# A change to a kernel

A Trainium2 kernel in Tile for eight cores. Each change is traced through the code before it is run; then its result is given, and at the end why.

## The inputs

From the reference program:

~~~python
D_MODEL = 1024
BATCH = 1
SEQ = 256
DEPTH = 1
GRID_W = 64
N_DIFF_HEADS = 4
DIFF_HEAD_DIM = 64
DIFF_V_DIM = 2 * DIFF_HEAD_DIM
ROPE_THETA = 500000.0
ROPE_DIM = DIFF_HEAD_DIM // 4
Q_BLOCK = 128
N_NA_HEADS = 8
NA_HEAD_DIM = 64
NA_KR_MAX = 8
NA_KC = 16
A_QK_W = N_DIFF_HEADS * 2 * DIFF_HEAD_DIM
A_V_W = N_DIFF_HEADS * DIFF_V_DIM
B_W = N_NA_HEADS * NA_HEAD_DIM
IN_W = 2 * A_QK_W + A_V_W + 3 * B_W + 2 * D_MODEL
PEER_HEADS = 8
PEER_N_KEYS = 128
PEER_N_EXPERTS = PEER_N_KEYS * PEER_N_KEYS
PEER_QUERY_DIM = 256
PEER_TOPK = 16
PEER_TOKEN_BLOCK = 128
EPS = 1e-6
kernel_name = "hybrid_diffattn_natten_peer_block"
_drawn_inputs = setup_float32
def setup_float32(seed: int = 0) -> dict:
    key = jax.random.key(0)
    ks = jax.random.split(key, 20)
    f32 = jnp.float32
    nrm = lambda k, shape, scale: jax.random.normal(k, shape, f32) * scale
    return {
        "x": nrm(ks[0], (BATCH, SEQ, D_MODEL), 1.0),
        "w_in": nrm(ks[1], (DEPTH, D_MODEL, IN_W), D_MODEL ** -0.5),
        "w_proj_a": nrm(ks[2], (DEPTH, A_V_W, D_MODEL), A_V_W ** -0.5),
        "w_proj_b": nrm(ks[3], (DEPTH, B_W, D_MODEL), B_W ** -0.5),
        "w_out": nrm(ks[4], (DEPTH, D_MODEL, D_MODEL), D_MODEL ** -0.5),
        "norm_mix": 1.0 + nrm(ks[5], (DEPTH, D_MODEL), 0.02),
        "norm_ffn": 1.0 + nrm(ks[6], (DEPTH, D_MODEL), 0.02),
        "norm_final": 1.0 + nrm(ks[7], (D_MODEL,), 0.02),
        "lambda_q1": nrm(ks[8], (DEPTH, DIFF_HEAD_DIM), 0.1),
        "lambda_k1": nrm(ks[9], (DEPTH, DIFF_HEAD_DIM), 0.1),
        "lambda_q2": nrm(ks[10], (DEPTH, DIFF_HEAD_DIM), 0.1),
        "lambda_k2": nrm(ks[11], (DEPTH, DIFF_HEAD_DIM), 0.1),
        "diff_subln": 1.0 + nrm(ks[12], (DEPTH, DIFF_V_DIM), 0.02),
        "na_rpb": nrm(ks[13], (DEPTH, N_NA_HEADS, 2 * NA_KR_MAX - 1, 2 * NA_KC - 1), 0.1),
        "peer_w_query": nrm(ks[14], (DEPTH, D_MODEL, PEER_HEADS * PEER_QUERY_DIM), D_MODEL ** -0.5),
        "peer_sub_keys": nrm(ks[15], (DEPTH, PEER_HEADS, 2, PEER_N_KEYS, PEER_QUERY_DIM // 2), (PEER_QUERY_DIM // 2) ** -0.5),
        "peer_u": nrm(ks[16], (DEPTH, PEER_N_EXPERTS, D_MODEL), D_MODEL ** -0.5),
        "peer_v": nrm(ks[17], (DEPTH, PEER_N_EXPERTS, D_MODEL), 0.5),
    }
def setup_float32(seed=0):
    import zlib
    import numpy as np
    out = dict(_drawn_inputs(seed))
    spreads = {}
    factors = {'norm_final': 2.866, 'lambda_k1': 4.413, 'lambda_q2': 4.713}
    for name, (base, spread) in spreads.items():
        noise = np.random.default_rng([zlib.crc32(name.encode()), seed]).standard_normal(out[name].shape)
        drawn = base * np.exp(spread * noise) if base else spread * noise
        out[name] = __import__('jax').numpy.asarray(drawn.astype(out[name].dtype))
    for name, factor in factors.items():
        out[name] = (out[name] * factor).astype(out[name].dtype)
    return out
def setup_inputs():
    return {k: jnp.asarray(v).astype(jnp.bfloat16) for k, v in setup_float32(0).items()}
~~~

## The kernel

This version passes the check below. Parts that the changes do not touch are left out, as marked.

~~~python
import ml_dtypes
import numpy as np
import concourse.bass as bass
from concourse import mybir
BF = mybir.dt.bfloat16
F16 = mybir.dt.float16
F32 = mybir.dt.float32
I32 = mybir.dt.int32
U32 = mybir.dt.uint32
ACT = mybir.ActivationFunctionType
ALU = mybir.AluOpType
AX = mybir.AxisListType
ENG = mybir.EngineType
EPS = 1e-6
NEG = -1.0e30
LOWEST = -3.0e38
PE_TURNED = ((3, 0), (3, 1), (6, 0), (6, 1))
def input_shard_spec():
    s = ("core_a", "core_b", "hbm")
    return {"peer_u": (None, s, None), "peer_v": (None, s, None), "w_proj_b": (None, None, s)}
def _rope_tables():
    inv = 500000.0 ** (-np.arange(0, 16, 2, dtype=np.float64) / 16.0)
    tok = np.concatenate([np.arange(0, 256, 2), np.arange(1, 256, 2)])
    ang = tok[None, :].astype(np.float64) * inv[:, None]
    c = np.concatenate([np.cos(ang)] * 2).astype(np.float32)
    s = np.concatenate([np.sin(ang)] * 2).astype(np.float32)
    return np.stack([np.concatenate([-0.125 * c[:, h * 128:h * 128 + 128], c, -0.125 * s[:, h * 128:h * 128 + 128], s], axis=1)
                     for h in range(2)])
def _consts():
    p = np.arange(128)
    ident = np.eye(128)
    rot = np.zeros((128, 128))
    for m in (0, 64):
        for i in range(8):
            rot[m + 8 + i, m + i] = -1.0
            rot[m + i, m + 8 + i] = 1.0
    selo = np.zeros((128, 2, 32))
    for o in range(2):
        selo[p, o, o * 16 + p % 16] = 1.0
    perm = np.zeros((128, 32))
    perm[np.arange(32), np.arange(32) % 2 * 16 + np.arange(32) // 2] = 1.0
    hm128 = np.repeat((p[:, None] // 16 == np.arange(8)[None]).astype(float), 16, axis=1)
    sel16 = (p[:, None] % 16 == np.arange(16)[None]).astype(float)
    iota = np.tile(np.arange(128.0), (128, 1))
    psel = np.zeros((128, 2, 32))
    keep = np.zeros((128, 2, 32))
    for r in range(64):
        c = 63 - r
        psel[r, c % 2, c // 2] = -1.0
        cs = min(max(c - 8, 0), 48)
        kc = np.arange(64)
        keep[r] = ((kc >= cs) & (kc < cs + 16)).astype(float).reshape(32, 2).T
    out = np.where(keep > 0, 0.0, NEG)
    first = [ident, rot, psel.reshape(128, 64), keep.reshape(128, 64), out.reshape(128, 64)]
    rest = [selo.reshape(128, 64), sel16, perm, hm128, iota]
    return [np.concatenate(a, axis=1).astype(ml_dtypes.bfloat16) for a in (first, rest)]
def kernel(tc, ins, outs):
    nc = tc.nc
    out = outs[0]
    pid = nc.partition_id()
    head = pid // 2
    par = pid % 2
    groups = [list(range(8))]
    c1, c2 = _consts()
    cst_d = nc.inline_tensor(c1, name="k_consts")
    cst2_d = nc.inline_tensor(c2, name="k_consts2")
    rope_d = nc.inline_tensor(_rope_tables(), name="k_rope")
    blk_d = nc.inline_tensor(np.tile(np.eye(16, dtype=np.float32), (8, 8)), name="k_blk")
    with tc.tile_pool(name="big", bufs=1) as bigp, tc.tile_pool(name="e", bufs=1) as ep, \
         tc.tile_pool(name="a", bufs=1) as ap, \
         tc.psum_pool(name="ps", bufs=4) as pp, tc.psum_pool(name="pt", bufs=3) as pt, \
         tc.psum_pool(name="ph", bufs=1) as ph, \
         tc.tile_pool(name="dr", bufs=1, space=bass.MemoryType.DRAM) as dp, \
         nc.allow_low_precision("bf16 matmul operands"), \
         nc.allow_non_contiguous_dma("weight slices"), \
         tc.manual_schedule(engines={ENG.PE, ENG.DVE, ENG.Activation, ENG.Pool, ENG.SP}):
        V, S, G = nc.vector, nc.scalar, nc.gpsimd
        def T(shape, dt=F32, name=None):
            return ap.tile(shape, dt, name=name)
        spot = {"early": 0, "late": 0}
        def _place(kind, shape, dt, name):
            size = int(np.prod(shape[1:])) * (2 if dt == BF else 4)
            at = spot[kind]
            spot[kind] += -(-size // 64) * 64
            return ep.tile(shape, dt, name=name, offset=at)
        def E(shape, dt=F32, name=None):
            return _place("early", shape, dt, name)
        def L(shape, dt=F32, name=None):
            size = int(np.prod(shape[1:])) * (2 if dt == BF else 4)
            at = spot["late"]
            spot["late"] += size
            assert spot["late"] <= 32768
            return bigp.tile(shape, dt, name=name, offset=at)
        def M(shape, dt, name, at):
            return ep.tile(shape, dt, name=name, offset=at)
        def PS(dt=F32, shape=None):
            return pp.tile(shape or [128, 512], dt, name="ps", tag="ps")
        def PT(dt=F32, shape=None):
            return pt.tile(shape or [128, 512], dt, name="pt", tag="pt")
# ... lines 100 to 106 left out
        prec = [T([128, 1024], BF, "prec0"), T([128, 896], BF, "prec1a"), T([128, 128], BF, "prec1b")]
        fin = [T([128, 1024], BF, f"fin{n}") for n in range(2)]
        rall = T([128, 1], F32, "rall")
        cc_cm = tc.collective(replica_groups=groups, sems=15+1,
                              shared_outs=[t[:] for t in (yall, yallb, mrec, *x2, rsall, rmsg, *grec[0], *grec[1], *prec, *fin, rall)])
        cc = cc_cm.__enter__()
        s_y, s_m, s_x0, s_x1, s_r, s_e0, s_g0, s_g0b, s_g1, s_g1b, s_p0, s_p1, s_p2, s_f0, s_f1, s_yb = cc.sems
        bulk_ = []
        def after(d, first):
            tc.add_manual_dep(d.ins, first.ins.name,
                              mybir.DependencyInfo(mybir.DependencyClass.Sync, mybir.DependencyReason.DATA),
                              reason="keep the queue short")
        def bulk(out, in_, depth=2, behind=None):
            outs_, ins_ = (out, in_) if isinstance(out, list) else ([out], [in_])
            ds = [nc.sync.dma_start(out=o, in_=i) for o, i in zip(outs_, ins_)]
            if len(bulk_) >= depth:
                after(ds[0], bulk_[-depth])
            if behind is not None:
                after(ds[0], behind)
            d = ds[-1]
            bulk_.append(d)
        tick = T([128, 8], F32, "tick")
        def sent(n):
            return G.memset(tick[:, n:n + 1], 0.0)
        V.memset(tick[:], 0.0)
        S.activation(out=tick[:, 7:8], in_=tick[:, 7:8], func=ACT.Exp)
        xd = ins["x"][0].rearrange("(x j) d -> j x d", j=2)
        xs = [E([128, 1024], BF, f"xs{t}") for t in range(2)]
        nc.sync.dma_start(out=xs[0][:], in_=xd[0])
        nc.sync.dma_start(out=xs[1][:], in_=xd[1])
        cb = T([128, 448], BF, "cb")
        S.dma_start(out=cb[:], in_=cst_d[:, :])
# ... lines 139 to 147 left out
        S.dma_start(out=gro[8:9, :], in_=ins["diff_subln"][0:1, :])
        S.dma_start(out=gffn[:], in_=ins["norm_ffn"][0, :].rearrange("(p c) -> p c", c=8))
# ... lines 150 to 158 left out
        wg = E([128, 8, 256], BF, "wg")
        nc.sync.dma_start(out=wk_a[:], in_=win[:, :, bass.ds(head * 128 + 512, 128)])
        nc.sync.dma_start(out=wq_a[:], in_=win[:, :, bass.ds(head * 128, 128)])
        rope = E([128, 768], F32, "rope")
        V.memset(rope[:, 0:128], -0.125)
        V.memset(rope[:, 128:384], 1.0)
        V.memset(rope[:, 384:768], 0.0)
        for m in (0, 64):
            nc.sync.dma_start(out=rope[m:m + 16, :], in_=rope_d[bass.ds(par, 1), :, :].rearrange("a p f -> (a p) f"))
        nbias = E([64, 7, 64], BF, "nbias")
        rpw = bass.AP(ins["na_rpb"][:].tensor, 76, [[465, 8], [1, 64], [31, 7], [1, 64]])
        nc.sync.dma_start(out=nbias[:], in_=rpw[bass.ds(pid, 1)].rearrange("a p r k -> (a p) r k"))
        nc.sync.dma_start(out=wqk_b[:, :, 0:64], in_=win[:, :, bass.ds(pid * 64 + 1536, 64)])
        nc.sync.dma_start(out=wqk_b[:, :, 64:128], in_=win[:, :, bass.ds(pid * 64 + 2048, 64)])
        nc.sync.dma_start(out=wv[:, :, 0:128], in_=win[:, :, bass.ds(head * 128 + 1024, 128)])
        nc.sync.dma_start(out=wv[:, :, 128:192], in_=win[:, :, bass.ds(pid * 64 + 2560, 64)])
        nc.sync.dma_start(out=wg[:, :, 0:128], in_=win[:, :, bass.ds(pid * 128 + 3072, 128)])
        nc.sync.dma_start(out=wg[:, :, 128:256], in_=win[:, :, bass.ds(pid * 128 + 4096, 128)])
        wpa = T([128, 4, 128], BF, "wpa")
        nc.sync.dma_start(out=wpa[:], in_=ins["w_proj_a"][0].rearrange("(c p) n -> p c n", p=128)[:, :, bass.ds(pid * 128, 128)])
        wpb = T([128, 4, 128], BF, "wpb")
        nc.sync.dma_start(out=wpb[:], in_=ins["w_proj_b"][0].rearrange("(p c) n -> p c n", c=4))
        wo = T([128, 1024], BF, "wo")
        nc.sync.dma_start(out=wo[:], in_=ins["w_out"][0, bass.ds(pid * 128, 128), :])
        nc.sync.dma_start(out=cb2[:], in_=cst2_d[:, :])
        wq = T([128, 8, 256], BF, "wq")
        skn = E([128, 2, 128], BF, "skn")
        nc.sync.dma_start(out=skn[:], in_=ins["peer_sub_keys"][0, bass.ds(pid, 1)].rearrange("h q (k b) d -> (h q k) b d", b=2))
        uts = [bigp.tile([128, 2, 4, 128, 2], BF, name=f"ut{n}", offset=32768 + n * 4096) for n in range(8)]
        vts = [M([128, 2, 1024], BF, f"vt{n}", n * 4096) for n in range(8)]
# ... lines 189 to 191 left out
        def load_u(n, behind=None, ks=(0, 1), depth=2):
            if ks[0] == 0:
                us[n] = bigp.tile([128, 2, 1024], BF, name=f"us{n}", offset=n * 4096)
            if (n, ks[0]) in PE_TURNED:
                bulk(us[n][:, ks[0]:ks[-1] + 1], ins["peer_u"][0].rearrange("(i j) d -> j i d", j=128)[:, n * 2 + ks[0]:n * 2 + ks[-1] + 1, :],
                     behind=behind, depth=depth)
                return
            bulk([us[n][a * 32:a * 32 + 32, ks[0]:ks[-1] + 1].rearrange("p k (b f) -> p (k b) f", b=4) for a in range(4)],
                 [bass.AP(ud, (n * 2 + ks[0]) * 131072 + a * 256, [[1024, 32], [32768, len(ks) * 4], [1, 256]]) for a in range(4)],
                 behind=behind, depth=depth)
        def load_v(n, behind=None):
            bulk(vts[n][:], vd[:, n * 2:n * 2 + 2, :], behind=behind)
        def turn_u(n, ks=(0, 1)):
            for k in ks:
                if (n, k) in PE_TURNED:
                    tp = PS(BF, [128, 8, 128])
                    for c in range(8):
                        nc.tensor.transpose(tp[:, c, :], us[n][:, k].rearrange("p (d c) -> p c d", c=8)[:, c], ident)
                    S.copy(out=uts[n][:, k].rearrange("p c e two -> p (c e two)"), in_=tp[:].rearrange("p c e -> p (c e)"))
                    continue
                V.transpose(out=uts[n][:, k].rearrange("p c e two -> p (c e two)").bitcast(U32).rearrange("p (c b j) -> p c b j", c=4, b=4),
                            in_=us[n][:, k].bitcast(U32).rearrange("p (b i c) -> p c b i", b=4, c=4))
# ... lines 214 to 217 left out
        hn = ph.tile([128, 512], F32, name="hn")
        def keep_warm(n):
            for _ in range(n):
                nc.tensor.matmul(hn[:], lhsT=warm[:, 0:128], rhs=warm[:], start=True, stop=True)
        keep_warm(9)
        halfn = T([128, 32], F32, "halfn")
        G.memset(halfn[:], -0.5)
# ... lines 225 to 227 left out
        S.activation(out=junk[:], in_=xs[0][:], func=ACT.Square, scale=1.0 / 32, accum_out=ssx[:, 0:1])
        V.scalar_tensor_tensor(out=junk2[:, 0:512], in0=xs[1][:, 0:512], scalar=1.0 / 1024, in1=xs[1][:, 0:512],
                               op0=ALU.mult, op1=ALU.mult, accum_out=ssx[:, 1:2])
        S.activation(out=junk2[:, 512:1024], in_=xs[1][:, 512:1024], func=ACT.Square, scale=1.0 / 32, accum_out=ssx[:, 2:3])
        rsx = T([128, 2], F32, "rsx")
        for t in range(2):
            if t == 0:
                G.tensor_scalar(out=rsx[:, 0:1], in0=ssx[:, 0:1], scalar1=EPS, scalar2=None, op0=ALU.add)
            else:
                V.tensor_scalar(out=rsx[:, 1:2], in0=ssx[:, 1:2], scalar1=ssx[:, 2:3], scalar2=EPS, op0=ALU.add, op1=ALU.add)
            G.tensor_tensor(out=rsx[:, t:t + 1], in0=rsx[:, t:t + 1], in1=halfn[:, 0:1], op=ALU.pow)
# ... lines 239 to 259 left out
        for t in range(2):
            V.tensor_scalar(out=xn[t][:], in0=xs[t][:], scalar1=rsx[:, t:t + 1], scalar2=None, op0=ALU.mult)
            if t == 1:
                gm = T([128, 9], F32, "gm")
# ... lines 264 to 267 left out
        for t in range(2):
            for c in range(8):
                nc.tensor.transpose(tps[c // 2][:, c % 2, t * 128:(t + 1) * 128], xn[t][:, c * 128:(c + 1) * 128], ident)
        keep_warm(4)
        for c4 in range(4):
            tp = tps[c4]
            if c4 % 2 == 0:
                V.tensor_tensor(out=xnT[:, c4 * 2:c4 * 2 + 2, :], in0=tp[:],
                                in1=gm32[:, c4 * 2:c4 * 2 + 2].unsqueeze(2).to_broadcast([128, 2, 256]), op=ALU.mult)
            else:
                for c in range(2):
                    S.activation(out=xnT[:, c4 * 2 + c, :], in_=tp[:, c, :], func=ACT.Copy,
# ... lines 280 to 292 left out
        S.copy(out=qkT[:, 128:384], in_=kps[:, 0:256])
        V.tensor_tensor(out=t1[:, 128:384], in0=kps[:, 0:256], in1=rope[:, 128:384], op=ALU.mult)
        krp, qrp = PS(), PS()
        nc.tensor.matmul(krp[:, 0:256], lhsT=rot, rhs=qkT[:, 128:384], start=True, stop=True)
        S.copy(out=qkT[:, 0:128], in_=qps[:, 0:128])
        nq = PT(F32, [64, 256])
        nk = PT(F32, [64, 256])
        def na_proj(dst, h, cs):
            for c in cs:
                nc.tensor.matmul(dst[:], lhsT=wqk_b[:, c, h * 64:(h + 1) * 64], rhs=xnT[:, c, :],
                                 start=c == 0, stop=c == 7)
# ... lines 304 to 308 left out
        V.tensor_tensor(out=t2[:, 128:384], in0=krp[:, 0:256], in1=rope[:, 512:768], op=ALU.mult)
        V.tensor_tensor(out=t1[:, 0:128], in0=qps[:, 0:128], in1=rope[:, 0:128], op=ALU.mult)
        V.tensor_tensor(out=t2[:, 0:128], in0=qrp[:, 0:128], in1=rope[:, 384:512], op=ALU.mult)
        V.tensor_tensor(out=qkr[:], in0=t1[:], in1=t2[:], op=ALU.add)
        nqT = E([64, 256], BF, "nqT")
        S.mul(out=nqT[:], in_=nq[:], mul=-0.125)
# ... lines 315 to 323 left out
        V.tensor_reduce(out=mnd[:, 0:1], in_=sd[0][:, 0:256], axis=AX.X, op=ALU.min)
        V.tensor_reduce(out=mnd[:, 1:2], in_=sd[1][:, 0:256], axis=AX.X, op=ALU.min)
# ... lines 326 to 329 left out
        V.tensor_copy(out=nkT[:], in_=nk[:])
        V.tensor_reduce(out=ls[:], in_=prod[:], axis=AX.X, op=ALU.add)
        S.activation(out=ls[:], in_=ls[:], func=ACT.Exp)
# ... lines 333 to 340 left out
        def v_proj(t, cs=range(8)):
            for c in cs:
                nc.tensor.matmul(vps[t][:, 0:192], lhsT=xnT[:, c, t * 128:(t + 1) * 128],
                                 rhs=wv[:, c, :], start=c == 0, stop=c == 7)
# ... lines 345 to 350 left out
        V.reciprocal(out=rzd[:], in_=zd[:])
        for j in range(2):
            V.tensor_reduce(out=mnn[:, j:j + 1], in_=sn[:, j * 256:(j + 1) * 256], axis=AX.X, op=ALU.min)
        V.scalar_tensor_tensor(out=neglam[:], in0=ls[:, 1:2], scalar=-0.2, in1=ls[:, 0:1], op0=ALU.add, op1=ALU.subtract)
        cmix = T([128, 1], F32, "cmix")
        V.scalar_tensor_tensor(out=cmix[:], in0=zd[:, 0:1], scalar=neglam[:], in1=rzd[:, 1:2],
                               op0=ALU.mult, op1=ALU.mult)
        V.tensor_scalar(out=ed[:, 1, :], in0=ed[:, 1, :], scalar1=cmix[:], scalar2=None, op0=ALU.mult)
        edS = E([128, 2, 2, 128], BF, "edS")
        def turn_d(m):
            edT = PT(BF, [128, 2, 128])
            for t in range(2):
                nc.tensor.transpose(edT[:, t, :], ed[:, m, t * 128:(t + 1) * 128], ident)
            V.tensor_copy(out=edS[:, m], in_=edT[:])
# ... lines 365 to 380 left out
        V.tensor_copy(out=enS[:], in_=enT[:])
# ... lines 382 to 390 left out
        V.reciprocal(out=rzn[:], in_=zn[:])
        sso = T([128, 1], F32, "sso")
        S.activation(out=junk[:, 0:128], in_=op_[:, 0:128], func=ACT.Square, scale=rzd[:, 0:1], accum_out=sso[:])
        G.tensor_scalar(out=sso[:], in0=sso[:], scalar1=1.0 / 128, scalar2=EPS, op0=ALU.mult, op1=ALU.add)
        G.tensor_tensor(out=sso[:], in0=sso[:], in1=halfn[:, 0:1], op=ALU.pow)
        V.scalar_tensor_tensor(out=y[:, 128:256].rearrange("p (a b) -> p a b", a=2),
                               in0=opn[:, 0:128].rearrange("p (a b) -> p a b", a=2), scalar=0.5,
                               in1=rzn[:].unsqueeze(2).to_broadcast([128, 2, 64]), op0=ALU.mult, op1=ALU.mult)
        rz4 = T([128, 1], F32, "rz4")
        V.tensor_scalar(out=rz4[:], in0=rzd[:, 0:1], scalar1=0.4, scalar2=None, op0=ALU.mult)
        gps = PT()
        def gate(g, cs):
            for c in cs:
                nc.tensor.matmul(gps[:, g * 256:(g + 1) * 256], lhsT=wg[:, c, g * 128:(g + 1) * 128], rhs=xnT[:, c, :],
                                 start=c == 0, stop=c == 7)
# ... lines 406 to 410 left out
        V.tensor_copy(out=ymb[:], in_=yPb[:])
# ... lines 412 to 417 left out
        V.tensor_scalar(out=y[:, 0:128], in0=op_[:, 0:128], scalar1=sso[:], scalar2=rz4[:], op0=ALU.mult, op1=ALU.mult)
        yP = PS(BF, [128, 128])
        nc.tensor.transpose(yP[:], y[:, 0:128], ident)
        ym = T([128, 128], BF, "ym")
        S.activation(out=ym[:], in_=yP[:], func=ACT.Copy, scale=gm[:, 8:9])
        inc = cc.remote_dma_broadcast_einops(yall[:], ym[:], remote_sem=s_y, repeat="R p f -> S p R f")
        cc.wait_inc(s_y, inc, acquire=[yall[:]])
        gate(1, range(8))
        tg = T([128, 2, 256], F32, "tg")
        S.activation(out=tg[:], in_=gps[:].rearrange("p (a b) -> p a b", a=2), func=ACT.Tanh, scale=0.5)
        y_sent = sent(0)
        load_u(0, y_sent)
        load_u(1)
        xz = T([128, 2, 1024], BF, "xz")
        G.memset(xz[:], 0.0)
        for j in range(2):
            G.tensor_copy(out=xz[:, j, bass.ds(pid * 128, 128)], in_=xs[j][:, bass.ds(pid * 128, 128)])
        G.tensor_copy(out=iotaR[:], in_=iota.unsqueeze(2).to_broadcast([128, 128, 16]))
        kT = T([128, 2, 128], BF, "kT")
        kp = PS(BF, [128, 2, 128])
        for k in range(2):
            nc.tensor.transpose(kp[:, k, :], skn[:, k, :], ident)
        V.tensor_copy(out=kT[:].rearrange("p q (k b) -> p b q k", b=2), in_=kp[:].rearrange("p b (q k) -> p b q k", q=2))
        wqT = M([128, 2, 1024], BF, "wqT", 24576)
        comb = M([128, 8, 256], F16, "comb", 28672)
        def turn_wq(b, copy):
            tp = PT(BF, [128, 2, 4, 128])
            for p in range(2):
                for c in range(4):
                    nc.tensor.transpose(tp[:, p, c, :], wq[:, b * 4 + c, p * 128:(p + 1) * 128], ident)
            if copy is None:
                return tp
            copy(out=wqT[:, :, b * 512:(b + 1) * 512], in_=tp[:].rearrange("p q c d -> p q (c d)"))
        def combine(c2, copy):
            cp = PS(F32, [128, 2, 2, 128])
            for c in range(2):
                for p in range(2):
                    r = (c2 * 2 + c) * 128
                    nc.tensor.matmul(cp[:, c, p, :], lhsT=wqT[:, p, r:r + 128], rhs=kT[:, p, :], start=True, stop=True)
            copy(out=comb[:, c2 * 2:c2 * 2 + 2, :], in_=cp[:].rearrange("p c q k -> p c (q k)"))
        turn_wq(0, S.copy)
        mT = T([128, 256], BF, "mT")
        msend = T([128, 2, 1024], BF, "msend")
        for j in range(2):
            pj = PS()
            for hd in range(4):
                nc.tensor.matmul(pj[:, 0:128], lhsT=wpa[:, hd, :], rhs=yall[:, 2 * hd + j, :],
                                 start=hd == 0, stop=hd == 3)
            for c in range(4):
                nc.tensor.matmul(pj[:, 128:256], lhsT=wpb[:, c, :], rhs=yallb[:, c, j * 128:(j + 1) * 128],
                                 start=c == 0, stop=c == 3)
            mg = T([128, 2, 128], F32, f"mg{j}")
            V.scalar_tensor_tensor(out=mg[:], in0=tg[:, :, j * 128:(j + 1) * 128], scalar=1.0,
                                   in1=pj[:, 0:256].rearrange("p (a b) -> p a b", a=2), op0=ALU.add, op1=ALU.mult)
            V.tensor_tensor(out=mT[:, j * 128:(j + 1) * 128], in0=mg[:, 0, :], in1=mg[:, 1, :], op=ALU.add)
        wq1 = turn_wq(1, None)
        m_inc = 0
        for j in range(2):
            for d in range(2):
                mp = PS()
                nc.tensor.matmul(mp[:], lhsT=mT[:, j * 128:(j + 1) * 128], rhs=wo[:, d * 512:(d + 1) * 512],
                                 start=True, stop=True)
                mo = msend[:, j].rearrange("p (c e) -> p e c", c=8)[:, d * 64:(d + 1) * 64]
                mi = mp[:].rearrange("p (e c) -> p e c", c=8)
                if d == 0:
                    S.copy(out=mo, in_=mi)
                elif j == 0:
                    V.tensor_copy(out=mo, in_=mi)
                else:
                    V.tensor_copy(out=mo[:, 0:32], in_=mi[:, 0:32])
                    S.copy(out=mo[:, 32:64], in_=mi[:, 32:64])
            m_inc += cc.remote_dma_broadcast_einops(mrec[:, j * 1024:(j + 1) * 1024], msend[:, j, :], remote_sem=s_m,
                                                    rearrange="R (S i) f -> S (R i) f")
        cc.wait_inc(s_m, m_inc, acquire=[mrec[:]])
        m_sent = sent(1)
        load_u(2, m_sent)
        S.copy(out=wqT[:, :, 512:1024], in_=wq1[:].rearrange("p q c d -> p q (c d)"))
        turn_u(0)
        rxP = PS(F32, [128, 64])
        for j in range(2):
            nc.tensor.matmul(rxP[:, 0:32], lhsT=rsx[:, j:j + 1].to_broadcast([128, 128]), rhs=sel[:, j], start=j == 0, stop=j == 1)
        for j in range(2):
            nc.tensor.matmul(rxP[0:32, 32:33], lhsT=sel[:, j], rhs=rsx[:, j:j + 1], start=j == 0, stop=j == 1)
        grs = T([128, 8, 32], F32, "grs")
        V.tensor_tensor(out=grs[:], in0=gffn.unsqueeze(2).to_broadcast([128, 8, 32]),
                        in1=rxP[:, 0:32].unsqueeze(1).to_broadcast([128, 8, 32]), op=ALU.mult)
        rx2 = T([32, 1], F32, "rx2")
        V.tensor_copy(out=rx2[:], in_=rxP[0:32, 32:33])
        V.tensor_tensor(out=rx2[:], in0=rx2[:], in1=rx2[:], op=ALU.mult)
        turn_u(1, (0,))
        hp = PS(F32, [128, 8, 32])
        for c in range(8):
            for j in range(2):
                nc.tensor.matmul(hp[:, c, j * 16:(j + 1) * 16], lhsT=xs[j][:].rearrange("p (d c) -> p c d", c=8)[:, c],
                                 rhs=cb[:, bass.ds(pid * 16, 16)], start=c == 0 and j == 0, stop=False,
                                 skip_group_check=True)
        keep_warm(3)
        for c in range(8):
            for j in range(2):
                nc.tensor.matmul(hp[:, c, j * 16:(j + 1) * 16], lhsT=mrec[:, j * 1024 + c * 128:j * 1024 + (c + 1) * 128],
                                 rhs=sel16, start=False, stop=c == 7 and j == 1, skip_group_check=True)
        xh = T([128, 8, 32], F16, "xh")
        for n in range(2):
            V.tensor_tensor(out=xh[:, n * 4:n * 4 + 4], in0=hp[:, n * 4:n * 4 + 4], in1=grs[:, n * 4:n * 4 + 4], op=ALU.mult)
            sem = (s_x0, s_x1)[n]
            inc = cc.remote_dma_broadcast_einops(x2[n][:], xh[:, n * 4:n * 4 + 4].rearrange("p c t -> p (c t)"),
                                                 remote_sem=sem, repeat="R p f -> S p R f")
            cc.wait_inc(sem, inc, acquire=[x2[n][:]])
        turn_u(1, (1,))
        sq = T([128, 8, 32], BF, "sq")
        S.activation(out=sq[:], in_=hp[:], func=ACT.Square, scale=1.0 / 32)
        combine(0, S.copy)
        combine(1, S.copy)
        ssP = PS(F32, [128, 64])
        for c in range(8):
            nc.tensor.matmul(ssP[0:32, 32:33], lhsT=sq[:, c, :], rhs=onesb[:, 0:1], start=c == 0, stop=c == 7)
        rsh = T([32, 1], F32, "rsh")
        V.tensor_scalar(out=rsh[:], in0=ssP[0:32, 32:33], scalar1=EPS, scalar2=rx2[:], op0=ALU.add, op1=ALU.mult)
        G.tensor_tensor(out=rsh[:], in0=rsh[:], in1=halfn[0:32, 0:1], op=ALU.pow)
        combine(2, V.tensor_copy)
        combine(3, S.copy)
        keep_warm(2)
        rsP = ssP[:, 0:32]
        nc.tensor.matmul(rsP, lhsT=rsh[:].to_broadcast([32, 128]), rhs=idf[:], start=True, stop=True)
        x2r = M([128, 8, 2, 128], F16, "x2r", 40960)
        def regroup(n):
            V.tensor_copy(out=x2r[:, n * 4:n * 4 + 4].rearrange("p c h (r t) -> p r (c h) t", r=8),
                          in_=x2[n][:].rearrange("p r (c t) -> p r c t", c=8))
        regroup(0)
        rsb = T([128, 2, 16], F16, "rsb")
        V.tensor_copy(out=rsb[:].rearrange("p j i -> p (j i)"), in_=rsP)
        inc = cc.remote_dma_broadcast_einops(rsall[:], rsb[:], remote_sem=s_r, repeat="R p j i -> S p j R i")
        cc.wait_inc(s_r, inc, acquire=[rsall[:]])
        regroup(1)
        x_sent = sent(2)
        for n in range(3, 8):
            load_u(n, x_sent if n == 3 else None)
        load_v(0)
        mx = T([128, 2048], F32, "mx")
        for k in range(4):
            j, e = k // 2, k % 2 * 64
            G.tensor_tensor(out=mx[:, k * 512:(k + 1) * 512].rearrange("p (e c) -> p e c", c=8),
                            in0=msend[:, j].rearrange("p (c e) -> p e c", c=8)[:, e:e + 64],
                            in1=xz[:, j].rearrange("p (e c) -> p e c", c=8)[:, e:e + 64], op=ALU.add)
        aa = M([128, 16, 2, 128], BF, "aa", 32768)
        ups = {}
        def turned(n, k, c):
            if (n, k) in PE_TURNED:
                return uts[n][:, k].rearrange("p c e two -> p (c e two)")[:, c * 128:(c + 1) * 128]
            return uts[n][:, k, c // 2, :, c % 2]
        def expert_u(n, ks=(0, 1), cs=(0, 8)):
            if ks[0] == 0 and cs[0] == 0:
                ups[n] = PT()
            for k in ks:
                for c in range(*cs):
                    nc.tensor.matmul(ups[n][:, k * 256:(k + 1) * 256], lhsT=turned(n, k, c),
                                     rhs=x2s[:, c], start=c == 0, stop=c == 7)
        turn_u(2, (0,))
        x2s = M([128, 8, 256], F16, "x2s", 45056)
        for c in range(0, 8, 2):
            V.tensor_tensor(out=x2s[:, c:c + 2], in0=x2r[:, c:c + 2].rearrange("p c h t -> p c (h t)"),
                            in1=rsall[:].rearrange("p j r i -> p (j r i)").unsqueeze(1).to_broadcast([128, 2, 256]), op=ALU.mult)
        turn_u(2, (1,))
        ssb = []
        scs = [PS(F32, [128, 256]) for _ in range(2)]
        for b in range(2):
            for hf in range(2):
                for c in range(b * 4, b * 4 + 4):
                    nc.tensor.matmul(scs[hf][:], lhsT=x2r[:, c, hf, :], rhs=comb[:, c, :], start=c == 0, stop=c == 7)
        rtP = PS(F32, [128, 2])
        for hf in range(2):
            nc.tensor.matmul(rtP[:, hf:hf + 1], lhsT=rsall[0:1, hf].rearrange("p r i -> p (r i)"), rhs=one16[:], start=True, stop=True)
        rt = T([128, 2], F32, "rt")
        V.tensor_copy(out=rt[:], in_=rtP[:])
        for hf in range(2):
            sb = T([128, 2, 128], F32, f"ssb{hf}")
            S.copy(out=sb[:], in_=scs[hf][:].rearrange("p (q k) -> p q k", q=2))
            ssb.append(sb)
        v16 = T([128, 2, 2, 16], F32, "v16")
        i16 = T([128, 2, 2, 16], U32, "i16")
        if_ = T([128, 2, 2, 16], F32, "if_")
        ct = T([128, 2, 78], F32, "ct")
        ex = T([128, 2, 78], F32, "ex")
        ci = T([128, 2, 62], F32, "ci")
        cw = T([128, 2, 62], F32, "cw")
        kk = T([128, 2, 62], F32, "kk")
        kw = T([128, 2, 62], F32, "kw")
        k16 = T([128, 2, 16], F32, "k16")
        zr = T([128, 2], F32, "zr")
        nm = T([128, 2], F32, "nm")
        kx = T([128, 2, 3, 16], I32, "kx")
        jb = T([128, 2, 3, 16], BF, "jb")
        ojs, ois = [], []
        wks_ = [[T([128, 128], F32, f"wk{hf}{p}") for p in range(2)] for hf in range(2)]
        def select(hf):
            v, wks, sb = v16[:, hf], wks_[hf], ssb[hf]
            for p in range(2):
                V.max(out=v[:, p, 0:8], in_=sb[:, p, :])
            for p in range(2):
                V.match_replace(out=wks[p][:], in_to_replace=v[:, p, 0:8], in_values=sb[:, p, :], imm_value=LOWEST)
            for p in range(2):
                V.max(out=v[:, p, 8:16], in_=wks[p][:])
        def outer(eng, dst, src):
            for o, a0, na, nb_ in ((0, 0, 2, 16), (32, 2, 2, 5), (42, 4, 4, 3), (54, 8, 8, 1)):
                eng.tensor_tensor(out=dst[:, :, o:o + na * nb_].rearrange("p h (a b) -> p h a b", a=na),
                                  in0=src[:, :, 0, a0:a0 + na].unsqueeze(3).to_broadcast([128, 2, na, nb_]),
                                  in1=src[:, :, 1, 0:nb_].unsqueeze(2).to_broadcast([128, 2, na, nb_]), op=ALU.add)
        def top16(dst, src, work, low):
            for hf in range(2):
                V.max(out=dst[:, hf, 0:8], in_=src[:, hf, :])
            for hf in range(2):
                V.match_replace(out=work[:, hf, :], in_to_replace=dst[:, hf, 0:8], in_values=src[:, hf, :], imm_value=low)
            for hf in range(2):
                V.max(out=dst[:, hf, 8:16], in_=work[:, hf, :])
        def candidates():
            cd = ct[:, :, 0:62]
            outer(V, cd, v16)
            V.scalar_tensor_tensor(out=nm[:], in0=cd[:, :, 0], scalar=-1.0, in1=rt[:], op0=ALU.mult, op1=ALU.mult)
            top16(ct[:, :, 62:78], cd, cw, LOWEST)
            for hf in range(2):
                S.activation(out=ex[:, hf, :], in_=ct[:, hf, :], func=ACT.Exp, scale=rt[:, hf:hf + 1], bias=nm[:, hf:hf + 1])
        def indices():
            for hf in range(2):
                for p in range(2):
                    V.max_index(out=i16[:, hf, p, 0:8], in_max=v16[:, hf, p, 0:8], in_values=ssb[hf][:, p, :])
                for p in range(2):
                    V.max_index(out=i16[:, hf, p, 8:16], in_max=v16[:, hf, p, 8:16], in_values=wks_[hf][p][:])
            G.tensor_scalar(out=if_[:, :, 0, :], in0=i16[:, :, 0, :], scalar1=131072.0, scalar2=1.0, op0=ALU.mult, op1=ALU.add)
            G.tensor_scalar(out=if_[:, :, 1, :], in0=i16[:, :, 1, :], scalar1=1024.0, scalar2=None, op0=ALU.mult)
            outer(G, ci, if_)
        def pick():
            V.tensor_reduce(out=zr[:], in_=ex[:, :, 62:78], axis=AX.X, op=ALU.add)
            kt = T([128, 2, 62], F32, "kt")
            V.scalar_tensor_tensor(out=kt[:], in0=ex[:, :, 0:62], scalar=1022.0, in1=ci[:], op0=ALU.mult, op1=ALU.add)
            V.reciprocal(out=zr[:], in_=zr[:])
            for hf in range(2):
                V.scalar_tensor_tensor(out=kk[:, hf], in0=ct[:, hf, 0:62], scalar=ct[:, hf, 77:78], in1=kt[:, hf],
# ... lines 655 to 657 left out
            V.tensor_copy(out=ki[:], in_=k16[:])
            V.tensor_scalar(out=zr[:], in0=zr[:], scalar1=1.0 / 1022, scalar2=None, op0=ALU.mult)
            V.tensor_scalar(out=kx[:, :, 2, :], in0=ki[:], scalar1=1023, scalar2=None, op0=ALU.bitwise_and)
            V.tensor_scalar(out=kx[:, :, 0, :], in0=ki[:], scalar1=17, scalar2=None, op0=ALU.logical_shift_right)
            V.tensor_scalar(out=kx[:, :, 1, :], in0=ki[:], scalar1=10, scalar2=127, op0=ALU.logical_shift_right,
                            op1=ALU.bitwise_and)
# ... lines 664 to 671 left out
        def expand():
            ze = T([128, 6, 8, 16], BF, "ze")
            V.tensor_tensor(out=ze[:], in0=rmsg[:].rearrange("p (a b) -> p a b", a=6).unsqueeze(2).to_broadcast([128, 6, 8, 16]),
                            in1=hm128.rearrange("p (a b) -> p a b", a=8).unsqueeze(1).to_broadcast([128, 6, 8, 16]),
                            op=ALU.mult)
            turn_u(5, (1,))
            zp = PS(F32, [128, 6, 16])
            for q in range(6):
                nc.tensor.matmul(zp[:, q, :], lhsT=ze[:, q].rearrange("p a b -> p (a b)"), rhs=sel16, start=True, stop=True)
            V.tensor_copy(out=jb[:].rearrange("p h a b -> p (h a) b"), in_=zp[:])
        def onehots(hf, t0, t1):
            if t0 == 0:
                ojs.append(L([128, 128, 16], BF, f"oj{hf}"))
                ois.append(L([128, 128, 16], BF, f"oi{hf}"))
            oj, oi, n = ojs[hf][:, :, t0:t1], ois[hf][:, :, t0:t1], t1 - t0
            for dst, q in ((oj, 1), (oi, 0)):
                V.tensor_tensor(out=dst, in0=iotaR[:, :, t0:t1],
                                in1=jb[:, hf, q, t0:t1].unsqueeze(1).to_broadcast([128, 128, n]), op=ALU.is_equal)
            for t in range(0, n, 4):
                V.tensor_tensor(out=oi[:, :, t:t + 4], in0=oi[:, :, t:t + 4],
                                in1=jb[:, hf, 2, t0 + t:t0 + t + 4].unsqueeze(1).to_broadcast([128, 128, 4]), op=ALU.mult)
        gss = []
        def gates(hf, t4s):
            if t4s[0] == 0:
                gss.append(L([128, 8, 16, 16], BF, f"gs{hf}"))
            gs = gss[hf]
            for t4 in t4s:
                gp = PS(F32, [128, 4, 128])
                for tt in range(4):
                    t = t4 * 4 + tt
                    nc.tensor.matmul(gp[:, tt, :], lhsT=ojs[hf][:, :, t], rhs=ois[hf][:, :, t], start=True, stop=True)
                S.copy(out=gs[:, :, :, t4 * 4:t4 * 4 + 4].rearrange("p s i t -> p t (s i)"), in_=gp[:])
        def send_gates(hf):
            for n in range(2):
                sem = (s_g0, s_g0b, s_g1, s_g1b)[hf * 2 + n]
                inc = cc.remote_dma_broadcast_einops(grec[hf][n][:], gss[hf][:, :, n * 8:n * 8 + 8].rearrange("p s i t -> p s (i t)"),
                                                     remote_sem=sem, rearrange="R P S F -> S P R F")
                cc.wait_inc(sem, inc, acquire=[grec[hf][n][:]])
        def gelu(n):
            S.activation(out=aa[:, n * 2:n * 2 + 2].rearrange("p a h b -> p (a h b)"), in_=ups[n][:], func=ACT.Gelu)
        gas = []
        def weigh(hf, i4s):
            if i4s[0] == 0:
                gas.append(L([128, 16, 128], BF, f"ga{hf}"))
            ga = gas[hf]
            for i4 in i4s:
                V.tensor_tensor(out=ga[:, i4 * 4:i4 * 4 + 4].rearrange("p i (r t) -> p i r t", r=8),
                                in0=aa[:, i4 * 4:i4 * 4 + 4, hf].rearrange("p i (r t) -> p i r t", r=8),
                                in1=grec[hf][i4 // 2][:, :, i4 % 2 * 64:i4 % 2 * 64 + 64].rearrange("p r (i t) -> p i r t", i=4),
                                op=ALU.mult)
        part = M([128, 2, 1024], BF, "part", 40960)
        accs = {}
        def expert_v(hf, c0, w, i0, i1):
            if i0 == 0:
                accs[hf, c0] = PT() if hf == 0 else PS()
            for i in range(i0, i1):
                nc.tensor.matmul(accs[hf, c0][:, 0:w], lhsT=gas[hf][:, i, :], rhs=vts[i // 2][:, i % 2, c0:c0 + w],
                                 start=i == 0, stop=i == 15)
        def evac_part(hf, c0, w):
            V.tensor_tensor(out=part[:, hf, c0:c0 + w], in0=accs[hf, c0][:, 0:w],
                            in1=mx[:, hf * 1024 + c0:hf * 1024 + c0 + w], op=ALU.add)
        def send_part(n):
            src = (part[:, 0, :], part[:, 1, 0:896], part[:, 1, 896:1024])[n]
            sem = (s_p0, s_p1, s_p2)[n]
            inc = cc.remote_dma_broadcast_einops(prec[n][:], src, remote_sem=sem, rearrange="R (S i) f -> S (R i) f")
            cc.wait_inc(sem, inc, acquire=[prec[n][:]])
        hns = [hn[:, 0:128], hn[:, 128:256]]
        def total(hf, n, q0, q1):
            for q in range(q0, q1):
                o = q % 2
                nc.tensor.matmul(hns[hf][q // 2 * 32:q // 2 * 32 + 32], lhsT=selo[:, o * 32:(o + 1) * 32],
                                 rhs=prec[n][:, (q - q0) * 128:(q - q0 + 1) * 128], start=hf == 0 and o == 0,
                                 stop=o == 1, skip_group_check=True, tile_position=(0, q // 2 * 32))
        ssf = T([128, 2], F32, "ssf")
        rsf = T([128, 2], F32, "rsf")
        fj = M([128, 2, 128], BF, "fj", 49152)
        fo_ = [M([128, 128], BF, f"fout{n}", 45056 + n * 256) for n in range(2)]
        ssqs = {}
        def norm_1(hf):
            S.activation(out=fj[:, hf], in_=hns[hf], func=ACT.Square, scale=1.0 / 32, accum_out=ssf[:, hf:hf + 1])
        def norm_2(hf):
            ssq = PT(F32, [128, 1])
            nc.tensor.matmul(ssq[:], lhsT=blk[:], rhs=ssf[:, hf:hf + 1], start=True, stop=True)
            ssqs[hf] = ssq
        def norm_3(hf):
            r = rsf[:, hf:hf + 1]
            V.tensor_scalar(out=r, in0=ssqs[hf][:], scalar1=EPS, scalar2=None, op0=ALU.add)
            G.tensor_tensor(out=r, in0=r, in1=halfn[:, 0:1], op=ALU.pow)
        def gather_out(hf):
            return cc.remote_dma_broadcast_einops(
                fin[hf][:], fo_[hf][:].rearrange_multi_partition("(q i) f -> q i f", q=8),
                remote_sem=(s_f0, s_f1)[hf], repeat="R q i f -> S (R i) (q f)")
        def finish_0():
            norm_3(0)
            V.scalar_tensor_tensor(out=fo_[0][:], in0=hns[0], scalar=rsf[:, 0:1], in1=gfin[:], op0=ALU.mult, op1=ALU.mult)
            cc.wait_inc(s_f0, gather_out(0), acquire=[fin[0][:]])
        fins = M([128, 1024], BF, "fins", 0)
        def finish_1():
            norm_1(1)
            V.tensor_tensor(out=fo_[1][:], in0=hns[1], in1=gfin[:], op=ALU.mult)
            inc = gather_out(1)
            norm_2(1)
            norm_3(1)
            inc += cc.remote_dma_broadcast_einops(rall[:], rsf[0:16, 1:2], remote_sem=s_f1, repeat="R i o -> S (R i) o")
            cc.wait_inc(s_f1, inc, acquire=[fin[1][:], rall[:]])
            V.tensor_scalar(out=fins[:], in0=fin[1][:], scalar1=rall[:], scalar2=None, op0=ALU.mult)
        ov = out[0].rearrange("(p j) d -> j p d", j=2)
        def store(hf, behind=None):
            d = nc.sync.dma_start(out=ov[hf], in_=(fin[0], fins)[hf][:])
            if behind is not None:
                after(d, behind)
        select(0)
        select(1)
        expert_u(0)
        turn_u(3)
        candidates()
        indices()
        expert_u(1)
        gelu(0)
        gelu(1)
        turn_u(4)
        pick()
        e_sent = sent(3)
        load_v(1, e_sent)
        load_v(2)
        load_v(3)
        load_v(4)
        expert_u(2)
        gelu(2)
        turn_u(6)
        expert_u(3)
        gelu(3)
        turn_u(5, (0,))
        expert_u(4, (0,))
        expand()
        expert_u(4, (1,))
        gelu(4)
        onehots(0, 0, 8)
        expert_u(5)
        gelu(5)
        expert_u(6, (0,))
        gates(0, (0, 1))
        onehots(0, 8, 16)
        gates(0, (2, 3))
        expert_u(6, (1,))
        send_gates(0)
        gelu(6)
        g_sent = sent(4)
        load_v(5, g_sent)
        load_v(6)
        load_v(7)
        blk = T([128, 128], F32, "blk")
        nc.sync.dma_start(out=blk[:], in_=blk_d[:, :])
        gfin = T([128, 128], BF, "gfin")
        nc.sync.dma_start(out=gfin[:], in_=bass.AP(ins["norm_final"][:].tensor, 0, [[128, 8], [0, 16], [1, 128]]))
        turn_u(7)
        expert_u(7)
        gelu(7)
        onehots(1, 0, 8)
        gates(1, (0, 1))
        weigh(0, (0, 1))
        weigh(0, (2, 3))
        onehots(1, 8, 16)
        expert_v(0, 0, 512, 0, 8)
        expert_v(0, 512, 512, 0, 8)
        gates(1, (2, 3))
        send_gates(1)
        expert_v(0, 0, 512, 8, 16)
        expert_v(0, 512, 512, 8, 16)
        weigh(1, (0,))
        evac_part(0, 0, 512)
        weigh(1, (1, 2))
        evac_part(0, 512, 512)
        weigh(1, (3,))
        send_part(0)
        expert_v(1, 0, 512, 0, 16)
        total(0, 0, 0, 8)
        norm_1(0)
        expert_v(1, 512, 384, 0, 4)
        norm_2(0)
        evac_part(1, 0, 512)
        finish_0()
        expert_v(1, 512, 384, 4, 16)
        evac_part(1, 512, 384)
        send_part(1)
        expert_v(1, 896, 128, 0, 16)
        total(1, 1, 0, 7)
        evac_part(1, 896, 128)
        send_part(2)
        store(0, sent(5))
        total(1, 2, 7, 8)
        finish_1()
        cc_cm.__exit__(None, None, None)
        store(1)
~~~

## The check

Each version is built for the chip and then run in the instruction-level simulator with its race detector on. The run must end, and the outputs must be finite and agree with the reference within bounds. A version can fail by a data race, a semaphore race, a deadlock, NaN or inf, wrong values, a read of memory that it has not written, or a refusal by the build. The simulator fills memory that was never written with NaN and refuses most reads of bytes that still belong to an earlier tile. Tile gives a tile its slot at its first write; tiles of one tag take their slots in the order in which the code first writes them, while other ready work may be reordered; a deadlock over slots is found when the kernel is built.

## Change 1, to the kernel above

~~~diff
--- before.py
+++ after.py
@@ -14,7 +14,7 @@
 EPS = 1e-6
 NEG = -1.0e30
 LOWEST = -3.0e38
-PE_TURNED = ((3, 0), (3, 1), (6, 0), (6, 1))
+PE_TURNED = ((2, 0), (3, 0), (3, 1), (6, 0))
 def input_shard_spec():
     s = ("core_a", "core_b", "hbm")
     return {"peer_u": (None, s, None), "peer_v": (None, s, None), "w_proj_b": (None, None, s)}
@@ -490,7 +490,8 @@
                                                     rearrange="R (S i) f -> S (R i) f")
         cc.wait_inc(s_m, m_inc, acquire=[mrec[:]])
         m_sent = sent(1)
-        load_u(2, m_sent)
+        load_u(2, m_sent, (0,))
+        load_u(2, None, (1,), 3)
         S.copy(out=wqT[:, :, 512:1024], in_=wq1[:].rearrange("p q c d -> p q (c d)"))
         turn_u(0)
         rxP = PS(F32, [128, 64])
@@ -536,7 +537,7 @@
         G.tensor_tensor(out=rsh[:], in0=rsh[:], in1=halfn[0:32, 0:1], op=ALU.pow)
         combine(2, V.tensor_copy)
         combine(3, S.copy)
-        keep_warm(2)
+        turn_u(2, (0,))
         rsP = ssP[:, 0:32]
         nc.tensor.matmul(rsP, lhsT=rsh[:].to_broadcast([32, 128]), rhs=idf[:], start=True, stop=True)
         x2r = M([128, 8, 2, 128], F16, "x2r", 40960)
@@ -551,7 +552,8 @@
         regroup(1)
         x_sent = sent(2)
         for n in range(3, 8):
-            load_u(n, x_sent if n == 3 else None)
+            for ks in ((0,), (1,)) if n == 6 else ((0, 1),):
+                load_u(n, x_sent if n == 3 else None, ks)
         load_v(0)
         mx = T([128, 2048], F32, "mx")
         for k in range(4):
@@ -572,12 +574,11 @@
                 for c in range(*cs):
                     nc.tensor.matmul(ups[n][:, k * 256:(k + 1) * 256], lhsT=turned(n, k, c),
                                      rhs=x2s[:, c], start=c == 0, stop=c == 7)
-        turn_u(2, (0,))
+        turn_u(2, (1,))
         x2s = M([128, 8, 256], F16, "x2s", 45056)
         for c in range(0, 8, 2):
             V.tensor_tensor(out=x2s[:, c:c + 2], in0=x2r[:, c:c + 2].rearrange("p c h t -> p c (h t)"),
                             in1=rsall[:].rearrange("p j r i -> p (j r i)").unsqueeze(1).to_broadcast([128, 2, 256]), op=ALU.mult)
-        turn_u(2, (1,))
         ssb = []
         scs = [PS(F32, [128, 256]) for _ in range(2)]
         for b in range(2):
@@ -765,7 +766,8 @@
             norm_3(0)
             V.scalar_tensor_tensor(out=fo_[0][:], in0=hns[0], scalar=rsf[:, 0:1], in1=gfin[:], op0=ALU.mult, op1=ALU.mult)
             cc.wait_inc(s_f0, gather_out(0), acquire=[fin[0][:]])
-        fins = M([128, 1024], BF, "fins", 0)
+        ov = out[0].rearrange("(p j) d -> j p d", j=2)
+        fins = [M([128, 512], BF, f"fins{n}", n * 1024) for n in range(2)]
         def finish_1():
             norm_1(1)
             V.tensor_tensor(out=fo_[1][:], in0=hns[1], in1=gfin[:], op=ALU.mult)
@@ -774,12 +776,12 @@
             norm_3(1)
             inc += cc.remote_dma_broadcast_einops(rall[:], rsf[0:16, 1:2], remote_sem=s_f1, repeat="R i o -> S (R i) o")
             cc.wait_inc(s_f1, inc, acquire=[fin[1][:], rall[:]])
-            V.tensor_scalar(out=fins[:], in0=fin[1][:], scalar1=rall[:], scalar2=None, op0=ALU.mult)
-        ov = out[0].rearrange("(p j) d -> j p d", j=2)
-        def store(hf, behind=None):
-            d = nc.sync.dma_start(out=ov[hf], in_=(fin[0], fins)[hf][:])
-            if behind is not None:
-                after(d, behind)
+            for n in range(2):
+                c = slice(n * 512, n * 512 + 512)
+                V.tensor_scalar(out=fins[n][:], in0=fin[1][:, c], scalar1=rall[:], scalar2=None, op0=ALU.mult)
+                (nc.sync, S)[n].dma_start(out=ov[1][:, c], in_=fins[n][:])
+        def store_0(behind):
+            after(nc.sync.dma_start(out=ov[0], in_=fin[0][:]), behind)
         select(0)
         select(1)
         expert_u(0)
@@ -798,7 +800,7 @@
         load_v(4)
         expert_u(2)
         gelu(2)
-        turn_u(6)
+        turn_u(6, (0,))
         expert_u(3)
         gelu(3)
         turn_u(5, (0,))
@@ -812,6 +814,7 @@
         expert_u(6, (0,))
         gates(0, (0, 1))
         onehots(0, 8, 16)
+        turn_u(6, (1,))
         gates(0, (2, 3))
         expert_u(6, (1,))
         send_gates(0)
@@ -858,8 +861,7 @@
         total(1, 1, 0, 7)
         evac_part(1, 896, 128)
         send_part(2)
-        store(0, sent(5))
+        store_0(sent(5))
         total(1, 2, 7, 8)
         finish_1()
         cc_cm.__exit__(None, None, None)
-        store(1)
~~~

### Trace

1. The hunks in order.
 - `PE_TURNED` drops (6,1) and gains (2,0). It selects the load layout, the turning engine and the read layout of `us`/`uts`.
 - `load_u(2, m_sent)` is split into block 0 (depth 2, behind `m_sent`) and block 1 (depth 3). SP queue, `us[2]`, list `bulk_`.
 - `keep_warm(2)` before `rsP` becomes `turn_u(2, (0,))`: PE, tag "ps", `S.copy`, `uts[2][:, 0]`.
 - Loads 3 to 7: n == 6 becomes two loads.
 - The V turns of us[2] around `x2s` become a single `turn_u(2, (1,))` before it.
 - `fins` becomes two [128, 512] tiles at ep bytes 0 and 1024. `finish_1` scales and stores each half, on SP and on Activation, before `cc_cm.__exit__`. `ov` moves up; `store` becomes `store_0`.
 - `turn_u(6)` becomes `turn_u(6, (0,))` in place, with `turn_u(6, (1,))` after `onehots(0, 8, 16)`.

2. Do loader, turner and reader agree for every (n, k)? The loader tests only `(n, ks[0]) in PE_TURNED`, so a two-block load must be uniform.
 - n = 0, 1, 4, 5, 7: neither block is listed, so the blocked layout serves both.
 - n = 3: both are listed and loaded together by rows `j`.
 - n = 2: (0,) takes the row layout, rows 4:5. (1,) takes the blocked layout.
 - n = 6: (0,) takes rows 12:13, (1,) is blocked.
 `turn_u` and `turned` test the same pair per k. Mixed layouts in one tile are therefore matched.

3. Are the single-block AP numbers right? For (2, 1), the source offset is (4+1)*131072 + a*256 with `[[1024, 32], [32768, 4], [1, 256]]`. One block is 128*1024 = 131072 elements, and b steps 32 rows = 32768. The destination `us[2][a*32:a*32+32, 1:2]` becomes [32, 4, 256], equal to the source. For (6, 1) the offset is 13*131072, whose last element lies within block 13. The two-block form reached k = 1 by its fifth 32768 step, the same address. Correct.

4. Is every byte of `us[2]` and `us[6]` written before it is read? `if ks[0] == 0: us[n] = bigp.tile(...)` runs only for the first half, so the second half writes the same tile. Block 0 is written by one DMA, block 1 by four. The PE transpose reads `us[2][:, 0]`, and V reads `us[2][:, 1].bitcast(U32)`. Tile derives waits from these accesses; no manual dependency is needed for the data. Closed.

5. Can the queue dependencies form a cycle? Before the hunk `bulk_` ends in u0, u1. u2a waits for u0 and `m_sent`; u2b with depth 3 waits for `bulk_[-3]` = u0. u3 waits for u2a and `x_sent`; u4 for u2b, u5 for u3, u6a for u4, u6b for u5, u7 for u6a, v0 for u6b. Every edge points backward. The new edge of concern is PE: the transposes of us[2] stand before the `rsP` matmul, which leads through `rsb` to `rsall`, `x_sent` and u3. u2a needs only `m_sent` and u0, and `m_sent = sent(1)` is on Pool ahead of the `rsb` send. So u2a never waits for `rsP`. Across cores, `s_m` needs only `msend` broadcasts, which precede the transposes on every core. No cycle.

6. Does the extra "ps" tile at that point overrun four slots? The "ps" order is: combine(0), combine(1), ssP, combine(2), combine(3), tp(2,0), scs0, scs1, rtP.
 - At tp the unavoidable holder is ssP, because `rsP = ssP[:, 0:32]` is read later by the `rsb` copy.
 - The combine tiles are freed by copies already coded on S or V. `hp` has its last read in the `sq` activation, also earlier.
 - So live is at most ssP, c2, c3, tp = 4, with c2 and c3 draining unaided.
 - scs0 and scs1 need tp drained by its `S.copy`, which waits only for the transposes. rtP needs ssP released by `V.tensor_copy(out=rsb...)`, earlier on V and dependent only on `rsP`, before the scores on PE.
 Later, `turn_u(6, (0,))` takes one "ps" tile where two were taken. No wait on a future release.

7. Is the new PE turn legal? tp is [128, 8, 128] bf16 = 2048 bytes, one bank. The input has 128 partitions and a 128-element stride-8 run, against `ident` in bf16. Each output is 128 unit-step elements starting at a multiple of 256 bytes, so every pair fills an aligned word, as the Trainium skill's PSUM page requires of 2-byte transposes. `S.copy` reads PSUM and writes bf16 in SBUF. The copied flat order c*128+e is what `turned` slices by `c * 128:(c + 1) * 128`. Correct values.

8. Does losing `keep_warm(2)` remove a needed write to `hn`? The earlier `keep_warm` calls wrote the same bank. `total(0, ...)` starts each quadrant with `start=hf == 0 and o == 0`, clearing the bits of the bank in that quadrant. The hf = 1 groups then overwrite at first and add at o = 1. Nothing reads the warming data. Closed.

9. Does the late turn of (6,1) read bytes already reused? `us[6]` occupies bigp 24576 to 28671. The L order is oj0 0, oi0 4096, gs0 8192, oj1 12288, oi1 16384, gs1 20480, ga0 24576, ga1 28672. ga0 is first written in `weigh(0, (0, 1))`, after `turn_u(6, (1,))` on V. At the turn, oj0 and oi0 (bytes 0 to 8191) are live and gs0 may be; none touches us[6]. `expert_u(6, (0,))` reads only `uts[6][:, 0]`, and `expert_u(6, (1,))` follows the turn in code, so Tile gives PE a wait. gs0 over us[2] follows both of that tile's turns. V needs u6b, whose queue predecessors need nothing from this part. Closed.

10. The x2s hunk: `turn_u(2, (1,))` reads us[2] block 1 and writes `uts[2][:, 1]`, while `expert_u(2)` comes much later. `x2s` still gets all four c pairs from `range(0, 8, 2)`. No change in values.

11. The tail. fins0 covers ep bytes 0 to 1023 and fins1 1024 to 2047, inside vt0's 0 to 4095. The last reader of vt0 is `expert_v(1, 896, 128, 0, 16)`, ahead of `finish_1`, so slot release comes from earlier PE work. The names differ and the byte ranges are disjoint. Each `V.tensor_scalar` reads `fin[1][:, c]`, acquired with `rall` by the preceding `wait_inc` on s_f1; both inputs start at partition 0, and 512 columns match.

12. Are the stores ordered and legal? n = 0 writes `ov[1][:, 0:512]` on SP and n = 1 writes columns 512:1024 on Activation: disjoint DRAM bytes and plain bf16 copies. The Trainium skill allows HWDGE issue from SP and ACT and gives no completion order between them. None is needed, since each DMA depends only on its own V write. Moving them before `__exit__` reads no shared buffer, because fins is not in `shared_outs`. `after(nc.sync.dma_start(...), behind)` still gets `sent(5)`, evaluated on Pool before the DMA is coded. `ov` is bound before both users. No gap remains here.

13. Weighing. No semaphore increment is added by hand, no slot wait points forward, and each layout pair matches. The riskiest new access is PE's read of `us[2][:, 0]` ahead of `rsP`. It is closed by `load_u(2, m_sent, (0,))`, which depends on `m_sent` and not on `x_sent`. The remaining doubt is the unprinted behaviour of collective exit with stores pending. The forecast is that the version passes.

Verdict before the run: it passes the check (chance of passing: 90 in 100).

### Result

The version passed the check.

## Why change 1 passed

A near version read memory that it had not written, or went out of bounds:

~~~text
concourse.bass_interp.WorkerFailure: Worker process crashed during simulation: 1 (exit code 1), 2 (exit code 1), 3 (exit code 1), 4 (exit code 1), 5 (exit code 1), 6 (exit code 1), 7 (exit code 1), 8 (exit code 1)
Worker 1 raised RuntimeError: Attempt to read data for sbuf tensor ut6_199 (id: 49) accessed memory that's uninitialized
(The other workers' errors are in this exception's `raised`, and on stderr.)
~~~

From that version to this one:

~~~diff
--- before.py
+++ after.py
@@ -815,4 +815,5 @@
         gates(0, (0, 1))
         onehots(0, 8, 16)
+        turn_u(6, (1,))
         gates(0, (2, 3))
         expert_u(6, (1,))
@@ -827,5 +828,4 @@
         gfin = T([128, 128], BF, "gfin")
         nc.sync.dma_start(out=gfin[:], in_=bass.AP(ins["norm_final"][:].tensor, 0, [[128, 8], [0, 16], [1, 128]]))
-        turn_u(6, (1,))
         turn_u(7)
         expert_u(7)
~~~

The place most easily broken is block (6,1), which left the PE for a separate V turn. `expert_u(6, (1,))` reads `uts[6][:, 1]` through `turned`, and the only writer of that half is `turn_u(6, (1,))`. The rule, from the check's own text and the message, is that a read of memory not yet written can fail. Tile derives waits from the accesses in code order, so a read coded before its only write has no earlier write to wait for.

The two differing hunks move that one line. In the near version it stood beside `turn_u(7)`, after `expert_u(6, (1,))`, and the simulator refused the read of "ut6_199" as "uninitialized". The message gives the tensor but not the reading instruction; in the printed code `uts[6]` is read only by the matmuls of `expert_u`, and the only such call on block 1, `expert_u(6, (1,))`, is coded there before the turn. In this version the turn follows `onehots(0, 8, 16)` and precedes `gates(0, (2, 3))` and that call, so the bytes exist and PE waits for V. Before the change, `turn_u(6)` turned both blocks well ahead.

The late place is also free of reuse: `us[6]` lies at bigp bytes 24576 to 28671, and `ga0`, which takes those bytes, is first written in `weigh(0, (0, 1))`, later on V.

On a chip. No chip run of this version is shown, and a pass in the simulator leaves that open.

The trace in hindsight. The forecast was right. Step 9 decided it: "`expert_u(6, (1,))` follows the turn in code, so Tile gives PE a wait".

Step 3 is false in "by its fifth 32768 step": four steps make 131072, and a fifth would reach 163840.

Step 6 is false in "scs0 and scs1 need tp drained" and "rtP needs ssP released". The three new tiles need any three of the four slots held by ssP, c2, c3 and tp; c2 and c3 alone can serve two. Its conclusion holds.

Step 13 ranked the `us[2][:, 0]` read riskiest; that is a judgement and not a false statement, though the near version broke on `uts[6][:, 1]`. Its doubt about stores coded before the collective exit is settled for the simulator only.

To carry over. When a block of a shared tile is moved to another engine and its turn is placed later, find the first code line that reads that block and check that the turn stands before it and before any tile that reuses the source bytes.
